# A change to a kernel

A Trainium2 kernel in raw Bass. Each change is traced through the code before it is run; then its result is given, and at the end why.

## The inputs

From the reference program:

~~~python
D_MODEL = 1024
BATCH = 1
SEQ = 512
DEPTH = 1
HEAD_DIM = 64
MIX_WIDTH = D_MODEL
NSA_WIDTH = MIX_WIDTH // 2
DSA_WIDTH = MIX_WIDTH - NSA_WIDTH
NSA_HEADS = NSA_WIDTH // HEAD_DIM
NSA_KV_HEADS = 2
NSA_KV_W = NSA_KV_HEADS * HEAD_DIM
DSA_HEADS = DSA_WIDTH // HEAD_DIM
DSA_KV_HEADS = 2
DSA_KV_W = DSA_KV_HEADS * HEAD_DIM
IDX_HEADS = 4
IDX_DIM = 64
CMP_BLOCK = 32
CMP_STRIDE = 16
CMP_HIDDEN = 256
SEL_BLOCK = 64
SEL_TOPN = 16
WINDOW = 512
DSA_TOPK_MAX = 256
ROPE_THETA = 10000.0
EPS = 1e-6
Q_BLOCK = 128
SEL_Q_BLOCK = 64
NEG = -1e30
FORCE = 1e6
ATTN_SCALE = HEAD_DIM ** -0.5
IN_WIDTHS = (NSA_WIDTH, NSA_KV_W, NSA_KV_W, NSA_KV_W, NSA_KV_W, NSA_KV_W, NSA_KV_W,
             3 * NSA_HEADS, NSA_WIDTH,
             DSA_WIDTH, DSA_KV_W, DSA_KV_W, IDX_HEADS * IDX_DIM, IDX_DIM, IDX_HEADS, DSA_WIDTH)
IN_COLS = sum(IN_WIDTHS)
DEPTH_2 = 2
LRU_WIDTH = D_MODEL
LRU_BLOCKS = 8
LRU_BLOCK_W = LRU_WIDTH // LRU_BLOCKS
CONV_W = 4
LRU_C = 8.0
MLA_HEADS = 8
def setup_inputs(seed=0):
    out = dict(first_inputs(seed))
    for name, value in second_inputs(seed + 1).items():
        if name != "x":
            out[name + "_2"] = value
    return out
def setup_inputs(seed=0):
    import zlib
    import numpy as np
    out = dict(_drawn_inputs(seed))
    spreads = {}
    factors = {'norm_gain': 8.0,
     'nsa_q_gain': 8.0,
     'nsa_kc_gain': 31.504,
     'nsa_ks_gain': 8.0,
     'nsa_kw_gain': 8.0,
     'cmp_pe_k': 8.0,
     'cmp_k_b1': 29.639,
     'cmp_pe_v': 12.041,
     'cmp_v_b1': 64.0,
     'dsa_q_gain': 8.0,
     'dsa_k_gain': 8.0,
     'conv_b_2': 200.0,
     'lru_ba_2': 200.0,
     'lru_bx_2': 200.0,
     'q_norm_g_2': 64.0,
     'kv_norm_g_2': 64.0,
     'final_norm_g_2': 143.72,
     'b_ada_2': 7.228,
     'conv_w_2': 7.153,
     'lru_wa_2': 64.0,
     'lru_wx_2': 22.332,
     'lru_a_param_2': 64.0,
     'w_ffn_in_2': 8.0,
     'w_ffn_out_2': 8.0}
    for name, (base, spread) in spreads.items():
        noise = np.random.default_rng([zlib.crc32(name.encode()), seed]).standard_normal(out[name].shape)
        drawn = base * np.exp(spread * noise) if base else spread * noise
        out[name] = __import__('jax').numpy.asarray(drawn.astype(out[name].dtype))
    for name, factor in factors.items():
        out[name] = (out[name] * factor).astype(out[name].dtype)
    return out
~~~

## The kernel

This version passes the check below. Parts that the changes do not touch are left out, as marked.

~~~python
import math
from contextlib import ExitStack
import numpy as np
import concourse.bass as bass
from concourse import mybir
ALU = mybir.AluOpType
ACT = mybir.ActivationFunctionType
F32 = mybir.dt.float32
F32R = mybir.dt.float32r
BF16 = mybir.dt.bfloat16
I32 = mybir.dt.int32
AX_X = mybir.AxisListType.X
P = 128
D = 1024
KD = D // P
S = 512
NT = S // P
HEADS = 8
DH = 64
HALF = DH // 2
NCMP = 32
# ... lines 22 to 24 left out
Q_RANK, KV_RANK = 256, 128
# ... lines 26 to 34 left out
RAW_RING = 7
SPLIT_RING = 4
# ... lines 37 to 116 left out
MODS = mod_points()
PB_ADA, PCONV_W, PCONV_B, PBA, PBX, PA, PQG, PKVG, PCOLS = 0, 48, 80, 88, 96, 104, 112, 114, 115
# ... lines 119 to 125 stand in the diff
)
UNITS1 = [(b, h % 4, h // 4, qt) for h in range(HEADS) for b in (0, 1) for qt in range(NT)]
UNITS1 += [(2, h % 4, h // 4, qt) for h in range(HEADS) for qt in range(NT)]
NSA_UNITS = 2 * HEADS * NT
RING1, T_LAG1, O_LAG1 = 8, 6, 8
GROUPS1 = len(UNITS1) // NT
def group_at(u):
    v = u - O_LAG1
    return v // NT if v >= 0 and v % NT == NT - 1 else None
def pair_of(e):
    return e // 4 if e < NSA_UNITS // NT else 4 + (e - NSA_UNITS // NT) // 2
def pair_units(c):
# ... lines 138 to 157 stand in the diff
    return NT * list(HEAD_GROUPS).index(g) + tt
def cmp_tile(u, step):
    return CMP_START.index(u - step) if u - step in CMP_START else None
# ... lines 161 to 163 left out
def program(nc, a, known):
    note = {}
    with ExitStack() as ctx:
        base = (nc.sbuf_base + 63) // 64 * 64
        KB = 1024
        def at(name, shape, dt, off):
            return nc.alloc_sbuf_tensor_at(name, shape, dt, offset=base + int(off))
        X = at("X", [P, KD, S], F32, 0)
        HH = at("HH", [P, KD, S], F32R, 16 * KB)
        HL = at("HL", [P, KD, S], F32R, 32 * KB)
        RAW = [at(f"RAW{i}", [P, 1024], F32, (48 + 4 * i) * KB) for i in range(RAW_RING)]
        split0 = 48 + 4 * RAW_RING
        WH = [at(f"WH{i}", [P, 1024], F32R, (split0 + 8 * i) * KB) for i in range(SPLIT_RING)]
        WL = [at(f"WL{i}", [P, 1024], F32R, (split0 + 4 + 8 * i) * KB) for i in range(SPLIT_RING)]
# ... lines 178 to 205 left out
        def w(name, shape, dt, kb):
            return at(name, shape, dt, W0 + kb * KB)
        G = {1: w("G1", [P, NT, 512], F32, 0), 2: w("G2", [P, NT, 512], F32, 8),
             3: w("G3", [P, NT, 512], F32, 16)}
        VC = w("VC", [P, NT, 128], F32, 22)
        VZ = w("VZ", [P, NT, 13 * DH], F32, 24)
# ... lines 212 to 217 left out
        KC2 = w("KC2", [P, 2, 544], F32, 52)
        CA = w("CA", [P, 16, 2 * NCMP], F32, 56.25)
# ... lines 220 to 226 stand in the diff
        CS1 = w("CS1", [P, 2, NT, HALF], F32, 71.25)
        TMP = w("TMP", [P, 2, S], F32, 72.25)
# ... lines 229 to 236 left out
        cscmp = w("cscmp", [P, 2, HALF], F32, 91.125)
        cmask = w("cmask", [P, NT, NCMP], F32, 91.375)
# ... lines 239 to 250 stand in the diff
        YA = w("YA", [P, KD, S], F32, 0)
        YH = w("YH", [P, KD, S], F32R, 0)
# ... lines 253 to 261 left out
        KPH = w("KPH", [P, S], F32R, 52)
        KPL = w("KPL", [P, S], F32R, 54)
# ... lines 264 to 270 left out
        KVR = w("KVR", [P, NT, 448], F32, 72)
# ... lines 272 to 288 left out
        sem = {name: ctx.enter_context(nc.semaphore(name)) for name in SEMAPHORES}
        step = sem["step"]
        count = dict.fromkeys(SEMAPHORES, 0)
        def mark(name, *key, by=1):
            count[name] += by
            note[(name,) + key] = count[name]
            return by
        def value(*key):
            if known and key not in known:
                raise KeyError(key)
            return known.get(key, 1)
# ... lines 300 to 311 left out
        def hi(key):
            return WH[WSLOT[key] % SPLIT_RING]
        def lo(key):
            return WL[WSLOT[key] % SPLIT_RING]
        def bank_of(*key):
            return bank[known.get(("bank",) + key, 0)]
# ... lines 318 to 321 left out
        def scale_of(tag):
# ... lines 323 to 328 stand in the diff
            return x[:, c, :].rearrange("p (t q) -> p t q", t=NT)
        block = ctx.enter_context(nc.Block())
        @block.sync
        def _(sp):
# ... lines 333 to 366 left out
        def _(pool):
# ... lines 368 to 413 left out
            def add_ada(k):
                i = k[2]
                acc = accumulator(0, i // 8)
                pool.wait_ge(sem["pool_set"], max(1, count["pool_set"]))
# ... lines 418 to 431 left out
            nc.gpsimd.memset(TKM[:], 0.0).then_inc(sem["pool_set"], mark("pool_set", "tkm"))
            nc.gpsimd.memset(VBLK[:], 0.0).then_inc(sem["pool_set"], mark("pool_set", 0))
            nc.gpsimd.memset(KC2[:], 0.0).then_inc(sem["pool_set"], mark("pool_set", 1))
            nc.gpsimd.memset(VZ[:], 0.0).then_inc(sem["pool_set"], mark("pool_set", "vz"))
# ... lines 436 to 439 left out
            for kv in range(2):
                pass_through(("p1", (4, 2)[kv], 3))
                pool.wait_ge(sem["consts"], value("consts", "all"))
                pool.wait_ge(sem["read_act"], value("read_act", "tc", kv))
                if kv:
                    pool.wait_ge(sem["full"], value("full", "hid", 0))
                for i in range(2):
                    src = KC2[:, :, 16 * i:16 * i + 16 * NCMP].rearrange(
                        "p g (c b t) -> p b g c t", b=8, t=2)[:, :, :, :, 0]
                    nc.gpsimd.tensor_tensor(
                        CA[:, 8 * i:8 * i + 8, :].rearrange("p b (g c) -> p b g c", g=2), src,
                        pe2[:, kv, 8 * i:8 * i + 8].rearrange("p (b o q) -> p b o q", o=1, q=1).broadcast_to(
# ... lines 452 to 462 stand in the diff
                pool.wait_ge(sem["p_inv"], value("p_inv", v))
                p_, over = PR[v % RING1][:, 0:n], COEF1[:, v % 16:v % 16 + 1]
                if br == 2:
                    ins = nc.gpsimd.tensor_scalar(p_, p_, over, ones[:, 0:1], ALU.mult, ALU.mult)
                else:
                    col = 3 * (4 * g + j) + 1 + br
                    ins = nc.gpsimd.tensor_scalar(p_, p_, over, gate[:, qt, col:col + 1], ALU.mult, ALU.mult)
                ins.then_inc(sem["p_pool"], mark("p_pool", v))
                if v - 1 in ATT_ADA:
                    pass_to(SLOT[("ada", 0, ATT_ADA.index(v - 1))] + 1)
# ... lines 473 to 478 stand in the diff
                    pass_through(("o1", O1_PASS.index(v)), 0)
# ... lines 480 to 486 left out
        def _(act):
            split_next = [0]
            def split_through(key, ahead=SPLIT_RING - 1):
                last = min(WSLOT[key] + ahead, len(WEIGHTS) - 1)
                while split_next[0] <= last:
# ... lines 492 to 495 left out
                    nc.scalar.activation(hi(k)[:], raw(k)[:], ACT.Copy).then_inc(sem["w_hi"], mark("w_hi", *k))
                    split_next[0] += 1
            def evict(dst, *key, func=ACT.Copy, **kw):
                act.wait_ge(sem["full"], value("full", *key))
                b = bank_of(*key)
                n = int(np.prod(dst.shape[1:]))
                return nc.scalar.activation(dst, b[0:dst.shape[0], 0:n], func, **kw).then_inc(
                    sem["read_act"], mark("read_act", *key))
# ... lines 504 to 519 left out
            def norm_hi(tag, tmp, shift):
# ... lines 521 to 524 left out
                for k in range(KD):
# ... lines 526 to 532 left out
                    ins = nc.scalar.activation(HH[:, k, :], tmp[:, k % 2, :], ACT.Identity, bias=shift[:, k:k + 1])
                    ins.then_inc(sem["h_hi"], mark("h_hi", tag, k))
# ... lines 535 to 542 left out
            act.wait_ge(sem["pool_set"], value("pool_set", "tkm"))
# ... lines 544 to 547 left out
                    sem["h_hi"], mark("h_hi", "n1", k))
# ... lines 549 to 570 left out
                sem["lru_par"], mark("lru_par", 0))
            act.wait_ge(sem["lru_par"], value("lru_par", 0))
            nc.scalar.activation(lt[:, 1], lt[:, 0], ACT.Exp, scale=-1.0).then_inc(
                sem["lru_par"], mark("lru_par", 1))
            split_through(("p1", 1, 3), 0)
            def evict_group(g):
                split_through(("p1", g, 3), 0 if g in (2, 3, 6) else SPLIT_RING - 1)
                if g == 4:
                    act.wait_ge(sem["pool_set"], value("pool_set", "vz"))
                if g == 0:
                    act.wait_ge(step, value("rstd", "n1"))
                for tt in range(NT):
                    act.wait_ge(sem["full"], value("full", "p1", g, tt))
# ... lines 584 to 590 left out
                            sem["read_act"], mark("read_act", "p1", g, tt))
# ... lines 592 to 604 left out
                                sem["read_act"], mark("read_act", "p1", g, tt))
                        else:
                            evict(G[g][:, tt, :], "p1", g, tt, func=ACT.Identity, scale=rstd)
                    else:
                        act.wait_ge(sem["iscore"], value("iscore", 3, 3))
                        if tt == NT - 1:
                            act.wait_ge(sem["topk"], value("topk", 2))
                        evict(Z[:, tt, (g - 5) * 512:(g - 4) * 512], "p1", g, tt, func=ACT.Silu, scale=rstd)
            def relus(qt):
                n = (qt + 1) * P
                for h in range(1, 4):
                    if qt > 1:
                        act.wait_ge(sem["iscore"], value("iscore", qt - 1, h))
                    evict(RELU[:, h - 1, 0:n], "idx", qt, h, func=ACT.Relu)
            def shift_in(kv):
                act.wait_ge(sem["full"], value("full", "tc", kv))
                b = bank_of("tc", kv)
                act.wait_ge(sem["pool_set"], value("pool_set", 1))
                if kv:
                    act.wait_ge(sem["ca"], value("ca", 0, 1))
# ... lines 625 to 627 left out
                last.then_inc(sem["read_act"], mark("read_act", "tc", kv))
            evict_group(0)
            act.wait_ge(sem["lru_w"], value("lru_w"))
            nc.scalar.activation(lt[:, 3], lt[:, 2], ACT.Ln).then_inc(sem["lru_par"], mark("lru_par", 2))
# ... lines 632 to 646 left out
            for kv in range(2):
                evict(HIDT[:, kv].rearrange("p c t -> p (c t)"), "ht", kv)
            evict(CK[0:2 * NCMP, 0, :], "co", 0)
            act.wait_ge(sem["full"], value("full", "co", 1))
            b = bank_of("co", 1)
            act.wait_ge(sem["pool_set"], value("pool_set", 0))
            for g in range(2):
                for r in range(4):
                    last = nc.scalar.activation(VBLK[32 * r:32 * r + 32, g, DH * r:DH * r + DH],
                                                b[32 * g:32 * g + 32, 0:DH], ACT.Copy)
# ... lines 657 to 675 stand in the diff
                k = ("ada", 0, i)
                cb, row = divmod(i, 8)
# ... lines 678 to 682 left out
                    act.wait_ge(sem["gated_in"], value("gated_in", 0, KD - 1))
                nc.scalar.activation(dst, raw(k)[:], ACT.Identity, scale=vec1[:, 2 * KD + row:2 * KD + row + 1]).then_inc(
# ... lines 685 to 697 stand in the diff
                v = u - T_LAG1
                if v >= 0 and mover(v) == "read_act":
                    e, qt = divmod(v, NT)
# ... lines 701 to 707 stand in the diff
                    n = (UNITS1[u][3] + 1) * P
                    act.wait_ge(sem["nmax"], value("nmax", 1, u))
                    if u >= RING1:
                        act.wait_ge(sem["full"], value("full", "t", 1, u - RING1))
                    act.wait_ge(sem["full"], value("full", "s", 1, u))
                    b = bank_of("s", 1, u)
# ... lines 714 to 719 stand in the diff
                    nc.scalar.activation(PC[:, qt % 2], PC[:, qt % 2], ACT.Exp).then_inc(
                        sem["cmp_exp"], mark("cmp_exp", qt))
                qt = cmp_tile(u, CMP_MOVE)
                if qt is not None:
                    act.wait_ge(sem["full"], value("full", "ct", qt))
                    nc.scalar.activation(PTC[:, :, qt * P:(qt + 1) * P],
                                         bank_of("ct", qt)[:, 0:256].rearrange("p (g q) -> p g q", g=2),
                                         ACT.Copy).then_inc(sem["read_act"], mark("read_act", "ct", qt))
                if u in MIX_HI:
                    mix_hi(MIX_HI[u])
# ... lines 730 to 734 left out
            for layer in range(LAYERS):
# ... lines 736 to 755 left out
                            sem["mult"], mark("mult", L, n))
                for q in range(4):
                    split_through(("xl", L, 2 * q + L))
                    for n in (2 * q, 2 * q + 1):
# ... lines 760 to 762 left out
                            act.wait_ge(sem["full"], value("full", "li", L, n - 2))
                        nc.scalar.activation(XCH[:, n % 2, :], XC[:, n, :], ACT.Copy).then_inc(
# ... lines 765 to 774 left out
                            act.wait_ge(sem["read_dve"], value("read_dve", "kvq", L, NT - 1))
                        evict(LI[:, n % 4, :], "li", L, n, func=ACT.Sigmoid, bias=vec(PBX + n))
                        act.wait_ge(sem["read_act"], value("read_act", "lr", L, n))
# ... lines 778 to 793 left out
                    act.wait_ge(sem["full"], value("full", "tc2", L, i))
# ... lines 795 to 798 left out
                act.wait_ge(sem["full"], value("full", "tc2", L, 3))
# ... lines 800 to 813 left out
                    act.wait_ge(sem["full"], value("full", "tq", L, h))
                    if h >= 2:
                        act.wait_ge(sem["full"], value("full", "s", 2 + L, 4 * (h - 2) + 3))
# ... lines 817 to 824 left out
                            act.wait_ge(sem["full"], value("full", "o", 2 + L, h - 2))
                        act.wait_ge(sem["full"], value("full", "t", 2 + L, v))
# ... lines 827 to 831 left out
                            sem["read_act"], mark("read_act", "t", 2 + L, v))
# ... lines 833 to 837 left out
                            act.wait_ge(sem["full"], value("full", "t", 2 + L, u - RING))
                        act.wait_ge(sem["full"], value("full", "s", 2 + L, u))
# ... lines 840 to 843 left out
                            sem["read_act"], mark("read_act", "s", 2 + L, u))
# ... lines 845 to 860 left out
                            act.wait_ge(sem["full"], value("full", "s", 2 + L, 4 * (h - 1) + 3))
# ... lines 862 to 882 left out
                                sem["read_act"], mark("read_act", "fg", L, 0))
# ... lines 884 to 898 left out
        def _(dve):
# ... lines 900 to 905 left out
            def ada_one():
                k = ada_list[ada_next[0]]
                _, layer, i = k
# ... lines 909 to 912 left out
                if r == 0:
                    if cb >= 2 and (layer, cb) != (0, MLA_CB + 2):
                        dve.wait_ge(sem["full"], value("full", "mod", layer, cb - 2, 1))
                    elif cb < 2 and layer:
                        dve.wait_ge(sem["full"], value("full", "mod", layer - 1, ADA // 8 - 2 + cb, 1))
                    ins = V.tensor_scalar(acc, raw(k)[:], c, None, ALU.mult)
                else:
                    dve.wait_ge(sem["ada"], value("ada", layer, i - 1))
                    ins = V.scalar_tensor_tensor(out=acc, in0=raw(k)[:], scalar=c, in1=acc, op0=ALU.mult,
# ... lines 922 to 924 left out
            def mods(key):
                for layer, cb in MODS.get(key, ()):
                    cols = mod[:, layer, 8 * cb:8 * cb + 8]
                    for h in range(2):
                        dve.wait_ge(sem["full"], value("full", "mod", layer, cb, h))
                        b = bank_of("mod", layer, cb, h)
                        V.tensor_reduce(cols[:, 4 * h:4 * h + 4], b[:].rearrange("p (c k) -> p c k", c=4), AX_X,
                                        ALU.add).then_inc(sem["read_dve"], mark("read_dve", "mod", layer, cb, h))
                    dve.wait_ge(sem["read_dve"], value("read_dve", "mod", layer, cb, 1))
# ... lines 934 to 944 left out
            def shift_times(slot, shift, parts, dst):
                dve.wait_ge(landed[ring(slot)], loads(slot))
                for i, (k, col) in enumerate(parts):
                    n = dst.shape[1]
                    src = raw(slot)[:, col:col + n]
                    if k == 0:
                        ins = V.tensor_scalar(dst, src, shift[:, 0:1], None, ALU.mult)
                    else:
                        ins = V.scalar_tensor_tensor(out=dst, in0=src, scalar=shift[:, k:k + 1], in1=dst,
# ... lines 954 to 1007 left out
            def norm(tag, tmp, gain, shift):
                dve.wait_ge(sem["full"], value("full", "ss", tag))
# ... lines 1010 to 1014 left out
                dve.wait_ge(sem["full"], value("full", "rb", tag))
                b = bank_of("rb", tag)
                for k in range(KD + 1):
                    if k < KD:
# ... lines 1019 to 1021 left out
                        ins = V.scalar_tensor_tensor(out=dst, in0=X[:, k, :], scalar=gain[:, k:k + 1], in1=b[:],
                                                     op0=ALU.mult, op1=ALU.mult)
                        ins.then_inc(sem["normed"], mark("normed", tag, k))
                    if k and tag != "fin":
                        dve.wait_ge(sem["h_hi"], value("h_hi", tag, k - 1))
                        ins = V.scalar_tensor_tensor(out=HL[:, k - 1, :], in0=tmp(k - 1), scalar=shift[:, k - 1:k],
# ... lines 1028 to 1055 left out
            def tmp4(i, x4, buf=None):
                _, A, B, _ = x4.shape
# ... lines 1058 to 1078 left out
                dve.wait_ge(sem["cos_sin"], value("cos_sin"))
# ... lines 1080 to 1085 left out
                dve.wait_ge(sem["full"], value("full", "o", 2 + L, h))
# ... lines 1087 to 1097 left out
                dve.wait_ge(sem["h_hi"], value("h_hi", "n1", k))
# ... lines 1099 to 1124 left out
            dve.wait_ge(sem["full"], value("full", "ss", "n1"))
# ... lines 1126 to 1140 left out
            dve.wait_ge(sem["lru_par"], value("lru_par", 1))
            V.tensor_scalar(lt[:, 2], lt[:, 1], 1.0, None, ALU.add).then_inc(sem["lru_w"], mark("lru_w"))
            dve.wait_ge(sem["lru_w"], value("lru_w"))
# ... lines 1144 to 1151 left out
            dve.wait_ge(sem["lru_par"], value("lru_par", 2))
# ... lines 1153 to 1167 left out
                dve.wait_ge(sem["read_act"], value("read_act", "p1", 0, t + 1))
# ... lines 1169 to 1175 left out
            turn = TMP[:, 0, P:2 * P].rearrange("p (t f) -> p t f", t=NT)
# ... lines 1177 to 1210 left out
                dve.wait_ge(sem["read_act"], value("read_act", "p1", 1, 3))
# ... lines 1212 to 1225 left out
                    dve.wait_ge(sem["read_act"], value("read_act", "p1", g, t))
# ... lines 1227 to 1232 left out
            def index_scores(qt):
                n = (qt + 1) * P
                score = scores(qt)
                dve.wait_ge(sem["full"], value("full", "idx", qt, 0))
                b = bank_of("idx", qt, 0)
                V.tensor_scalar(score[:, 0:n], b[:, 0:n], 0.0, gate[:, qt, 24:25], ALU.max, ALU.mult).then_inc(
                    sem["read_dve"], mark("read_dve", "idx", qt, 0))
                dve.wait_ge(sem["read_dve"], value("read_dve", "idx", qt, 0))
                for h in range(1, 4):
                    dve.wait_ge(sem["read_act"], value("read_act", "idx", qt, h))
                    V.scalar_tensor_tensor(out=score[:, 0:n], in0=RELU[:, h - 1, 0:n],
                                           scalar=gate[:, qt, 24 + h:25 + h], in1=score[:, 0:n],
                                           op0=ALU.mult, op1=ALU.add).then_inc(
                        sem["iscore"], mark("iscore", qt, h))
                    dve.wait_ge(sem["iscore"], value("iscore", qt, h))
# ... lines 1248 to 1262 left out
            def topk_mask(qt):
                n = (qt + 1) * P
                V.tensor_scalar(MASKB[:, qt - 1, 0:n], scores(qt)[:, 0:n], TAKEN, NEG, ALU.not_equal, ALU.mult).then_inc(
                    sem["topk"], mark("topk", qt))
                dve.wait_ge(sem["topk"], value("topk", qt))
# ... lines 1268 to 1275 left out
            dve.wait_ge(sem["read_act"], value("read_act", "co", 0))
            C = 2 * NCMP
            c4 = CK[0:C, 0:1, :].rearrange("p a (b d) -> p a b d", b=1)
            V.tensor_tensor(CK[0:C, 1, :], CK[0:C, 0, :], CK[0:C, 0, :], ALU.mult).then_inc(step, 1)
            dve.wait_ge(step, own())
            V.tensor_reduce(kst[0:C, 0, 0:1], CK[0:C, 1, :], AX_X, ALU.add).then_inc(step, 1)
# ... lines 1282 to 1287 left out
            rope(c4, TAB[0:C, 0:1, 0:1, :], TAB[0:C, 1:2, 0:1, :], None,
                 CK[0:C, 1:2, :].rearrange("p a (b d) -> p a b d", b=1),
                 CK[0:C, 2:3, :].rearrange("p a (b d) -> p a b d", b=1))
            V.tensor_scalar(CK[0:C, 0, :], CK[0:C, 0, :], kst[0:C, 1, 0:1], None, ALU.mult).then_inc(step, 1)
            dve.wait_ge(step, own())
# ... lines 1293 to 1302 stand in the diff
                V.tensor_tensor(gated(c), bank_of("oc", c)[:].rearrange("p (t q) -> p t q", t=NT), gated(c),
                                ALU.mult).then_inc(
# ... lines 1305 to 1310 stand in the diff
            nU = len(UNITS1)
            for u in range(nU + O_LAG1):
                if u < nU:
                    n = (UNITS1[u][3] + 1) * P
                    dve.wait_ge(sem["full"], value("full", "s", 1, u))
# ... lines 1316 to 1319 left out
                if 0 <= v < nU:
                    dve.wait_ge(sem["read_act"], value("read_act", "s", 1, v))
                    V.reciprocal(COEF1[:, v % 16:v % 16 + 1], RSUM1[:, v % 16:v % 16 + 1]).then_inc(
                        sem["p_inv"], mark("p_inv", v))
                v = u - T_LAG1
                if 0 <= v < nU and mover(v) == "read_dve":
                    e, qt = divmod(v, NT)
# ... lines 1327 to 1334 stand in the diff
                    mix_low(MIX_LO_DVE[u])
                mods(("att", u))
                if u in TOPK_UNITS:
                    topk_round(3)
                    if u == TOPK_UNITS[-1]:
                        topk_mask(3)
                qt = cmp_tile(u, CMP_MASK)
                if qt is not None:
                    pc = PC[:, qt % 2]
                    if qt >= 2:
                        dve.wait_ge(sem["full"], value("full", "ct", qt - 2))
                    for g in range(2):
                        dve.wait_ge(sem["full"], value("full", "cs", qt, g))
                        b = bank_of("cs", qt, g)
                        V.tensor_tensor(pc[:, 4 * g:4 * g + 4], b[:, 0:P].rearrange("p (h c) -> p h c", c=NCMP),
                                        spread(cmask[:, qt, :], "p (o c) -> p o c", [P, 4, NCMP]), ALU.add).then_inc(
                            sem["read_dve"], mark("read_dve", "cs", qt, g))
                    dve.wait_ge(sem["read_dve"], value("read_dve", "cs", qt, 1))
                    V.tensor_reduce(CST[:, 0, :], pc, AX_X, ALU.max).then_inc(step, 1)
                    dve.wait_ge(step, own())
                    V.tensor_tensor(pc, pc, spread(CST[:, 0, :], "p (h o) -> p h o", [P, 8, NCMP]),
                                    ALU.subtract).then_inc(sem["cmp_shift"], mark("cmp_shift", qt))
# ... lines 1357 to 1375 left out
                dve.wait_ge(sem["full"], value("full", "o1", n))
# ... lines 1377 to 1382 left out
            for layer in range(LAYERS):
# ... lines 1384 to 1388 left out
                    dve.wait_ge(sem["read_act"], value("read_act", "kvq", L, NT - 1))
                else:
                    dve.wait_ge(sem["read_act"], value("read_act", "shift", L))
                    for t in range(NT):
                        dve.wait_ge(sem["full"], value("full", "kvq", L, t))
# ... lines 1394 to 1396 left out
                            sem["read_dve"], mark("read_dve", "kvq", L, t))
                    dve.wait_ge(sem["read_dve"], value("read_dve", "kvq", L, NT - 1))
# ... lines 1399 to 1413 left out
                def latent_turns():
                    for t in range(NT):
                        V.tensor_scalar(KVR[:, t, 0:Q_RANK], KVR[:, t, 0:Q_RANK], kst[:, 1, t:t + 1], None, ALU.mult)
                        ins = V.tensor_scalar(KVR[:, t, Q_RANK:384], KVR[:, t, Q_RANK:384],
# ... lines 1418 to 1429 left out
                def conv(n):
                    dve.wait_ge(sem["full"], value("full", "xl", L, n))
# ... lines 1432 to 1436 left out
                    for d in range(1, 4):
                        ins = V.scalar_tensor_tensor(out=xc[:, d:S], in0=b[:, 0:S - d],
# ... lines 1439 to 1514 left out
                for rows in (slice(0, DH), slice(DH, P)):
                    ins = V.tensor_tensor(KPL[rows, :], b[0:DH, :], KPH[0:DH, :].bitcast(F32), ALU.subtract)
# ... lines 1517 to 1583 left out
                for half in range(2):
# ... lines 1585 to 1612 left out
                    for n in range(KD):
# ... lines 1614 to 1616 left out
                        ins = V.scalar_tensor_tensor(out=X[:, n, :], in0=b[:],
# ... lines 1618 to 1634 left out
        def _(pe):
# ... lines 1636 to 1647 left out
            def last_reader(key):
                kind = key[0]
# ... lines 1650 to 1680 left out
            def dense_pair(keys, tag):
# ... lines 1682 to 1684 left out
                for k in range(KD):
# ... lines 1686 to 1692 left out
                    for i, key in enumerate(keys):
                        w_hi, _ = wpair(key, k * P, P)
# ... lines 1695 to 1727 left out
            def tokens(kind, slots, width, x, between=None):
                b = []
                for s, slot in enumerate(slots):
# ... lines 1731 to 1737 left out
                    for i, (tt, c) in enumerate(order):
# ... lines 1739 to 1743 left out
                            h_hi, h_lo = x(k)
# ... lines 1745 to 1756 left out
            def turn(key, srcs, rows=P):
                b = claim(*key)
                for tt, src in enumerate(srcs):
                    k = src.shape[0]
                    last = nc.tensor.transpose(b[0:rows, tt * k:(tt + 1) * k], src, ident[0:k, 0:k])
                full(last, *key)
# ... lines 1763 to 1826 left out
            def hidden(kv):
                pe.wait_ge(sem["ca"], value("ca", kv, 1))
# ... lines 1829 to 1844 left out
            pe.wait_ge(step, value("roped", 0))
# ... lines 1846 to 1849 left out
            pe.wait_ge(sem["read_act"], value("read_act", "p1", 1, 3))
# ... lines 1851 to 1855 left out
            pe.wait_ge(sem["read_act"], value("read_act", "p1", 4, 3))
# ... lines 1857 to 1866 left out
            for kv in range(2):
# ... lines 1868 to 1871 left out
                                            stop=(c == 1))
# ... lines 1873 to 1898 stand in the diff
                slot = ("o1", n)
# ... lines 1900 to 1906 left out
                    used(slot)
# ... lines 1908 to 1925 stand in the diff
                    pe.wait_ge(sem["cmp_p"], value("cmp_p", qt))
# ... lines 1927 to 1932 left out
                if u < nU:
# ... lines 1934 to 1941 stand in the diff
                        last = nc.tensor.matmul(b[:, 0:n], identb[:], MASKB[:, qt - 1, 0:n], start=False,
# ... lines 1943 to 1947 left out
                if 0 <= v < nU:
                    pe.wait_ge(sem["p_pool"], value("p_pool", v))
                    b = claim("t", 1, v)
                    for kb in range(UNITS1[v][3] + 1):
# ... lines 1952 to 1955 left out
                if e is not None:
                    br, j, g, _ = UNITS1[NT * e]
                    c = pair_of(e)
                    first, end = pair_units(c)
                    for name in ("read_act", "read_dve"):
# ... lines 1961 to 1963 left out
                    if NT * e == first:
                        pair_bank[c] = claim("oc", c, fixed=6 + c % 2)
# ... lines 1966 to 1972 stand in the diff
                    if c >= 4 and NT * e + NT - 1 == end:
                        note[("full", "oc", c)] = count["full"]
                for c in range(4):
                    if u == pair_done(c):
                        if c == 0:
                            pe.wait_ge(sem["read_act"], value("read_act", "ct", NT - 1))
                        full(nc.tensor.matmul(pair_bank[c][:], VBLK[:, c // 2, P * (c % 2):P * (c % 2) + P],
                                              PTC[:, c // 2, :], start=False, stop=True), "oc", c)
                for n, k0, k1 in O1_PARTS.get(u, ()):
# ... lines 1982 to 2143 left out
def lay_out(v):
    A = {k: np.asarray(x) for k, x in v.items()}
# ... lines 2146 to 2149 left out
    def rows(w):
# ... lines 2151 to 2253 left out
~~~

## The check

Each version is built for the chip and then run in the instruction-level simulator with its race detector on. The run must end, and the outputs must be finite and agree with the reference within bounds. A version can fail by a data race, a semaphore race, a deadlock, NaN or inf, wrong values, a read of memory that it has not written, or a refusal by the build. The simulator fills memory that was never written with NaN and refuses most reads of bytes that still belong to an earlier tile.

## Change 1, to the kernel above

~~~diff
--- before.py
+++ after.py
@@ -119,7 +119,7 @@
 G_Q, G_KC, G_KS, G_KW, G_QD, G_KD, G_ONE, G_ROWS = 0, 1, 2, 3, 4, 5, 6, 7
 SEMAPHORES = (
     "step", "consts", "x_in0", "x_in1", "x_in2", "x_in3", "x_in4", "w0_in", "w0_lo", "gain_in", "passed", "normed", "stored", "ada", "w_hi", "square", "sq_added", "n1_added", "norm_consts", "head_sq", "head_sq_read", "ada_scaled", "ada_sum", "pool_set",
-    "read_act", "full", "ca", "read_dve", "p_inv", "p_pool", "mix_lo", "h_hi", "lru_par", "lru_w", "topk", "iscore", "cos_sin",
+    "read_act", "full", "ca", "read_dve", "p_inv", "p_pool", "mix_lo", "stack_hi", "h_hi", "lru_par", "lru_w", "topk", "iscore", "cos_sin",
     "cmp_shift", "cmp_exp", "nmax", "mix_hi", "x_new", "conv", "xc_hi", "tanh", "lru_a", "one_aa", "mult",
     "ya_gated", "c_hi", "y_full", "y_hi", "hid", "hid_hi", "x_half", "h_lo", "yb", "y_lo", "cmp_p", "xc_lo",
     "p_norm", "hid_lo", "w_used", "gated_in", "rot_hi", "u_hi", "u_lo", "u_used", "shift_mul", "scaled",
@@ -138,20 +138,27 @@
     first = 16 * c if c < 4 else NSA_UNITS + 8 * (c - 4)
     return first, first + (16 if c < 4 else 8) - 1
 def pair_done(c):
-    return pair_units(c)[1] + O_LAG1 + (3 if c < 4 else 0)
+    return pair_units(c)[1] + O_LAG1 + (10 if c < 4 else 0)
 def mover(v):
     return "read_dve" if v >= 20 and v % NT == 0 else "read_act"
-MIX_HI = {66: 0, 69: 1, 72: 2, 79: 3, 97: 4, 98: 5, 99: 6}
-MIX_LO_POOL = {66: 0, 69: 1, 72: 2, 78: 3}
-MIX_LO_DVE = {98: 4, 99: 5, 100: 6}
-O1_PASS = (76, 82, 90)
+MIX_HI = {66: 0, 69: 1, 72: 2, 83: 3, 85: 4, 89: 5, 97: 6}
+MIX_LO_POOL = {70: 0, 73: 1, 77: 2, 86: 3, 89: 4, 92: 5}
+MIX_LO_DVE = {98: 6}
+O1_PASS = (76, 82)
 O1_PARTS = {101: ((0, 0, 3),), 102: ((0, 3, 5),), 103: ((0, 5, 7), (1, 0, 7), (0, 7, 8), (1, 7, 8))}
-GATE_TURN = 2
-O1_SPLITS = (75, 80, 88)
-CMP_START = (2, 6, 10, 14)
+GATE_TURN = {14 + 6 * c: c for c in range(KD)}
+TURNS = {5: ("tqn", 1), 8: ("tqn", 2), 11: ("tqn", 3), 13: ("tkc",)}
+TURNS.update({38 + 6 * j: ("tqd", j) for j in range(4)})
+CONVERT = {0: (("tk", 0, 1),), 1: (("tqn", 0, 1),), 2: (("tk", 1, 0),), 3: (("tk", 1, 1), ("tk", 2, 0)),
+           4: (("tk", 2, 1),), 13: (("tkc",),)}
+CONVERT.update({5 + 3 * (j - 1) + g: (("tqn", j, g),) for j in range(1, 4) for g in range(2)})
+CONVERT.update({38 + 6 * j + g: (("tqd", j, g),) for j in range(4) for g in range(2)})
+KEY_SLOT = (0, 1, 3)
+O1_SPLITS = (75, 80, 101)
+CMP_START = (15, 19, 23, 27)
 CMP_MASK, CMP_EXP, CMP_NORM, CMP_TURN, CMP_MOVE = 0, 1, 2, 5, 5
 TOPK_FIRST = 7
-TOPK_UNITS = tuple(range(20, 64, 5))
+TOPK_UNITS = tuple(range(28, 64, 4))
 assert TOPK_FIRST + len(TOPK_UNITS) == TOPK // 8
 HEAD_GROUPS = {1: 384, 2: 512, 3: 512}
 def head_square(g, tt):
@@ -220,7 +227,7 @@
         HID = w("HID", [P, 2, CMP_HID], F32, 60.25)
         HIDT = w("HIDT", [P, 2, 2, 2 * NCMP], F32, 62.25)
         CK = w("CK", [P, 3, DH], F32, 63.25)
-        KCT = w("KCT", [P, NCMP], F32, 64)
+        KCS = w("KCS", [P, 2, 2, NCMP], F32R, 62.25)
         VBLK = w("VBLK", [P, 2, 256], F32, 64.25)
         MASKB = w("MASKB", [P, 3, S], BF16, 66.25)
         TAB = w("TAB", [P, 2, NT, DH], F32, 69.25)
@@ -239,12 +246,9 @@
         cvalid = w("cvalid", [P, NT], F32, 91.875)
         TKM = w("TKM", [P, 8], F32, 91.9375)
         PTC = w("PTC", [P, 2, S], F32, 58)
-        PT1 = w("PT1", [P, 2, NT, S], F32, 8)
+        PT1 = (at("PT1a", [P, NT, S], F32, (split0 + 16) * KB), w("PT1b", [P, NT, S], F32, 8))
         RSUM1 = w("RSUM1", [P, 16], F32, 74.5)
         COEF1 = w("COEF1", [P, 16], F32, 74.625)
-        QNT = at("QNT", [P, 4, S], F32, 16 * KB)
-        QDT = at("QDT", [P, 4, S], F32, 24 * KB)
-        KT = at("KT", [P, 6, S], F32, 32 * KB)
         PR = [w(f"PR{i}", [P, S], F32, kb) for i, kb in enumerate((0, 2, 4, 6, 54, 56, 69.25, 72.25))]
         PC = at("PC", [P, 2, 8, NCMP], F32, 44 * KB)
         CST = at("CST", [P, 4, 8], F32, 46 * KB)
@@ -323,6 +327,13 @@
             return sc1[:, int(tag[1]), "mf".index(tag[0]), :]
         def first_square(k):
             return (RELU[:, 0, :], RELU[:, 1, :], TMP[:, 0, :], TMP[:, 1, :])[k % 4]
+        def rows_of(g):
+            return slice(DH * g, DH * g + DH)
+        def query_stack(kind, h):
+            return (HH if kind == "tqn" else HL)[:, h, :]
+        def key_stack(br, g):
+            cols = slice(S * g, S * g + S)
+            return WH[KEY_SLOT[br]][:, cols], WL[KEY_SLOT[br]][:, cols]
         def gated(c):
             return Z[:, :, c * P:(c + 1) * P]
         def chunked(x, c):
@@ -452,11 +463,6 @@
                             [P, 8, 2, NCMP]),
                         ALU.add).then_inc(sem["ca"], mark("ca", kv, i))
             pass_through(("p1", 6, 3), 0)
-            pool.wait_ge(sem["full"], value("full", "p1", 6, NT - 1))
-            for i in range(3):
-                nc.gpsimd.memset(KT[DH:P, 2 * i, :], 0.0)
-                nc.gpsimd.memset(KT[0:DH, 2 * i + 1, :], 0.0).then_inc(sem["pool_set"], mark("pool_set", 2 + i))
-            pool.wait_ge(sem["pool_set"], value("pool_set", 4))
             for v in range(len(UNITS1)):
                 br, j, g, qt = UNITS1[v]
                 n = (qt + 1) * P
@@ -473,6 +479,7 @@
                 if v in MIX_LO_POOL:
                     c = MIX_LO_POOL[v]
                     pool.wait_ge(sem["mix_hi"], value("mix_hi", c))
+                    pool.wait_ge(sem["full"], value("full", "s", 1, NSA_UNITS + 4 * c + 3))
                     nc.gpsimd.tensor_tensor(chunked(HL, c), gated(c), chunked(HH, c).bitcast(F32),
                                             ALU.subtract).then_inc(sem["mix_lo"], mark("mix_lo", c))
                 if v in O1_PASS:
@@ -657,19 +664,26 @@
             last.then_inc(sem["read_act"], mark("read_act", "co", 1))
             evict_group(5)
             evict_group(6)
-            for i in range(3):
-                act.wait_ge(sem["full"], value("full", "tk", i))
-                b = bank_of("tk", i)
-                nc.scalar.activation(KT[0:DH, 2 * i, :], b[0:DH, :], ACT.Copy)
-                nc.scalar.activation(KT[DH:P, 2 * i + 1, :], b[DH:P, :], ACT.Copy).then_inc(
-                    sem["read_act"], mark("read_act", "tk", i))
-            for i in range(4):
-                evict(QNT[:, i, :], "tqn", i)
-            act.wait_ge(sem["full"], value("full", "tkc"))
-            b = bank_of("tkc")
-            nc.scalar.activation(KCT[0:DH, :], b[0:DH, 0:NCMP], ACT.Copy)
-            nc.scalar.activation(KCT[DH:P, :], b[0:DH, NCMP:2 * NCMP], ACT.Copy).then_inc(
-                sem["read_act"], mark("read_act", "tkc"))
+            def stack(kind, *at_):
+                if kind == "tkc":
+                    act.wait_ge(sem["full"], value("full", "tkc"))
+                    b = bank_of("tkc")[0:DH, 0:2 * NCMP].rearrange("p (g c) -> p g c", g=2)
+                    nc.scalar.activation(KCS[0:DH, 0], b, ACT.Copy)
+                    nc.scalar.activation(KCS[DH:P, 0], b, ACT.Copy).then_inc(
+                        sem["stack_hi"], mark("stack_hi", "tkc"))
+                    return
+                i, g = at_
+                act.wait_ge(sem["full"], value("full", kind, i))
+                b = bank_of(kind, i)[rows_of(g), :]
+                if kind == "tk":
+                    k_hi, _ = key_stack(i, g)
+                    nc.scalar.activation(k_hi[rows_of(1 - g), :], b, ACT.Copy)
+                    ins = nc.scalar.activation(k_hi[rows_of(g), :], b, ACT.Copy)
+                else:
+                    ins = nc.scalar.activation(query_stack(kind, 4 * g + i)[rows_of(g), :], b, ACT.Copy)
+                ins.then_inc(sem["stack_hi"], mark("stack_hi", kind, i, g))
+            stack("tk", 0, 0)
+            stack("tqn", 0, 0)
             act.wait_ge(step, value("angles"))
             nc.scalar.activation(cs2[:], cs2[:], ACT.Sin).then_inc(sem["cos_sin"], mark("cos_sin"))
             def scale_ada(i):
@@ -685,13 +699,15 @@
                     sem["ada_scaled"], mark("ada_scaled", i))
             def mix_hi(c):
                 act.wait_ge(sem["read_dve"], value("read_dve", "oc", c))
-                act.wait_ge(sem["full"], value("full", "s", 1, NSA_UNITS - 1 if c < 4 else len(UNITS1) - 1))
+                act.wait_ge(sem["full"], value("full", "s", 1, NSA_UNITS - 1))
                 nc.scalar.activation(chunked(HH, c), gated(c), ACT.Copy).then_inc(sem["mix_hi"], mark("mix_hi", c))
             for u in range(len(UNITS1) + T_LAG1):
                 if u in O1_SPLITS:
+                    if u == O1_SPLITS[2]:
+                        act.wait_ge(sem["full"], value("full", "o", 1, GROUPS1 - 2))
                     split_through(("o1", O1_SPLITS.index(u)), 0)
-                c = u - GATE_TURN - 1
-                if 0 <= c < KD:
+                c = GATE_TURN.get(u - 1)
+                if c is not None:
                     act.wait_ge(sem["full"], value("full", "tz", c))
                     nc.scalar.activation(gated(c), bank_of("tz", c)[:].rearrange("p (t q) -> p t q", t=NT),
                                          ACT.Copy).then_inc(sem["read_act"], mark("read_act", "tz", c))
@@ -701,7 +717,7 @@
                     if e >= 2:
                         act.wait_ge(sem["full"], value("full", "o", 1, e - 2))
                     act.wait_ge(sem["full"], value("full", "t", 1, v))
-                    nc.scalar.activation(PT1[:, e % 2, 0:qt + 1, qt * P:(qt + 1) * P],
+                    nc.scalar.activation(PT1[e % 2][:, 0:qt + 1, qt * P:(qt + 1) * P],
                                          bank_of("t", 1, v)[:, 0:(qt + 1) * P].rearrange("p (k q) -> p k q", k=qt + 1),
                                          ACT.Copy).then_inc(sem["read_act"], mark("read_act", "t", 1, v))
                 if u < len(UNITS1):
@@ -714,6 +730,8 @@
                     nc.scalar.activation(PR[u % RING1][:, 0:n], b[:, 0:n], ACT.Exp, bias=nmax[:, u % 8:u % 8 + 1],
                                          accum_out=RSUM1[:, u % 16:u % 16 + 1]).then_inc(
                         sem["read_act"], mark("read_act", "s", 1, u))
+                for x in CONVERT.get(u, ()):
+                    stack(*x)
                 qt = cmp_tile(u, CMP_EXP)
                 if qt is not None:
                     act.wait_ge(sem["cmp_shift"], value("cmp_shift", qt))
@@ -1293,10 +1311,27 @@
             note[("cmp_key",)] = count["step"]
             for _ in range(TOPK_FIRST):
                 topk_round(3)
-            for i in range(4):
-                dve.wait_ge(sem["full"], value("full", "tqd", i))
-                b = bank_of("tqd", i)
-                V.tensor_copy(QDT[:, i, :], b[:]).then_inc(sem["read_dve"], mark("read_dve", "tqd", i))
+            def stack_low(kind, *at_):
+                dve.wait_ge(sem["stack_hi"], value("stack_hi", kind, *at_))
+                if kind == "tkc":
+                    b = bank_of("tkc")[0:DH, 0:2 * NCMP].rearrange("p (g c) -> p g c", g=2)
+                    for g in range(2):
+                        ins = V.tensor_tensor(KCS[rows_of(g), 1], b, KCS[0:DH, 0].bitcast(F32), ALU.subtract)
+                    ins.then_inc(sem["read_dve"], mark("read_dve", "tkc"))
+                    return
+                i, g = at_
+                b = bank_of(kind, i)[rows_of(g), :]
+                if kind == "tk":
+                    k_hi, k_lo = key_stack(i, g)
+                    for r in range(2):
+                        ins = V.tensor_tensor(k_lo[rows_of(r), :], b, k_hi[rows_of(g), :].bitcast(F32), ALU.subtract)
+                else:
+                    q = query_stack(kind, 4 * g + i)
+                    ins = V.tensor_tensor(q[rows_of(1 - g), :], b, q[rows_of(g), :].bitcast(F32), ALU.subtract)
+                ins.then_inc(sem["read_dve"], mark("read_dve", kind, i, g))
+                note[("read_dve", kind, i)] = count["read_dve"]
+            stack_low("tk", 0, 0)
+            stack_low("tqn", 0, 0)
             def mix_pair_out(c):
                 dve.wait_ge(sem["read_act"], value("read_act", "tz", c))
                 dve.wait_ge(sem["full"], value("full", "oc", c))
@@ -1305,6 +1340,7 @@
                     sem["read_dve"], mark("read_dve", "oc", c))
             def mix_low(c):
                 dve.wait_ge(sem["mix_hi"], value("mix_hi", c))
+                dve.wait_ge(sem["full"], value("full", "s", 1, NSA_UNITS + 4 * c + 3))
                 V.tensor_tensor(chunked(HL, c), gated(c), chunked(HH, c).bitcast(F32), ALU.subtract).then_inc(
                     sem["read_dve"], mark("read_dve", "mix", c))
             pair_at = {pair_done(c) + 1: c for c in range(KD)}
@@ -1327,8 +1363,10 @@
                     dve.wait_ge(sem["full"], value("full", "t", 1, v))
                     if e >= 2:
                         dve.wait_ge(sem["full"], value("full", "o", 1, e - 2))
-                    V.tensor_copy(PT1[:, e % 2, 0, qt * P:(qt + 1) * P], bank_of("t", 1, v)[:, 0:P]).then_inc(
+                    V.tensor_copy(PT1[e % 2][:, 0, qt * P:(qt + 1) * P], bank_of("t", 1, v)[:, 0:P]).then_inc(
                         sem["read_dve"], mark("read_dve", "t", 1, v))
+                for x in CONVERT.get(u, ()):
+                    stack_low(*x)
                 if u in pair_at:
                     mix_pair_out(pair_at[u])
                 if u in MIX_LO_DVE:
@@ -1873,26 +1911,25 @@
                 full(last, "co", kv)
             project(5)
             project(6)
-            pe.wait_ge(step, value("roped", 1))
-            for i in range(3):
-                turn(("tk", i), [G[1][:, tt, i * P:(i + 1) * P] for tt in range(NT)])
-            pe.wait_ge(step, value("roped", 2))
-            for i in range(4):
-                turn(("tqn", i), [G[2][:, tt, i * P:(i + 1) * P] for tt in range(NT)])
-            pe.wait_ge(step, value("cmp_key"))
-            turn(("tkc",), [CK[0:2 * NCMP, 0, :]], rows=DH)
-            pe.wait_ge(step, value("roped", 3))
-            for i in range(4):
-                turn(("tqd", i), [G[3][:, tt, i * P:(i + 1) * P] for tt in range(NT)])
+            def turned(kind, i=0):
+                if kind == "tkc":
+                    pe.wait_ge(step, value("cmp_key"))
+                    turn(("tkc",), [CK[0:2 * NCMP, 0, :]], rows=DH)
+                    return
+                group = {"tk": 1, "tqn": 2, "tqd": 3}[kind]
+                pe.wait_ge(step, value("roped", group))
+                turn((kind, i), [G[group][:, tt, i * P:(i + 1) * P] for tt in range(NT)])
+            turned("tk", 0)
+            turned("tqn", 0)
+            turned("tk", 1)
+            turned("tk", 2)
             nU = len(UNITS1)
-            pe.wait_ge(sem["read_dve"], value("read_dve", "tqd", 3))
             pe.wait_ge(step, value("setup"))
             pe.wait_ge(sem["topk"], value("topk", 2))
-            pe.wait_ge(sem["pool_set"], value("pool_set", 4))
             banks[0] = 6
             def mix_pair(k):
                 if first_use("mix", k):
-                    pe.wait_ge(*((sem["mix_lo"], value("mix_lo", k)) if k < 4 else
+                    pe.wait_ge(*((sem["mix_lo"], value("mix_lo", k)) if k < 6 else
                                  (sem["read_dve"], value("read_dve", "mix", k))))
                 return HH[:, k, :], HL[:, k, :]
             def o1_part(n, k0, k1):
@@ -1908,18 +1945,23 @@
             o1_bank, pair_bank = {}, {}
             for u in range(nU + O_LAG1):
                 mods(("att", u))
-                c = u - GATE_TURN
-                if 0 <= c < KD:
+                if u in TURNS:
+                    turned(*TURNS[u])
+                c = GATE_TURN.get(u)
+                if c is not None:
                     turn(("tz", c), [Z[:, tt, c * P:(c + 1) * P] for tt in range(NT)])
                 qt = cmp_tile(u, 0)
                 if qt is not None:
-                    pe.wait_ge(sem["read_act"], value("read_act", "tkc"))
+                    pe.wait_ge(sem["read_dve"], value("read_dve", "tkc"))
                     for g in range(2):
                         b = claim("cs", qt, g)
                         for j in range(4):
-                            last = nc.tensor.matmul(b[:, j * NCMP:(j + 1) * NCMP],
-                                                    QNT[DH * g:DH * g + DH, j, qt * P:(qt + 1) * P],
-                                                    KCT[DH * g:DH * g + DH, :], start=True, stop=True)
+                            if qt == 0:
+                                pe.wait_ge(sem["read_dve"], value("read_dve", "tqn", j, g))
+                            for part in range(2):
+                                last = nc.tensor.matmul(b[:, j * NCMP:(j + 1) * NCMP],
+                                                        query_stack("tqn", 4 * g + j)[:, qt * P:(qt + 1) * P],
+                                                        KCS[:, part, g, :], start=(part == 0), stop=(part == 1))
                         full(last, "cs", qt, g)
                 qt = cmp_tile(u, CMP_TURN)
                 if qt is not None:
@@ -1934,8 +1976,13 @@
                     br, j, g, qt = UNITS1[u]
                     n = (qt + 1) * P
                     b = claim("s", 1, u)
-                    nc.tensor.matmul(b[:, 0:n], (QNT if br < 2 else QDT)[:, j, qt * P:(qt + 1) * P],
-                                     KT[:, 2 * br + g, 0:n], start=True, stop=False)
+                    kind = "tqn" if br < 2 else "tqd"
+                    if qt == 0:
+                        pe.wait_ge(sem["read_dve"], value("read_dve", "tk", br, g))
+                        pe.wait_ge(sem["read_dve"], value("read_dve", kind, j, g))
+                    for i, part in enumerate(key_stack(br, g)):
+                        nc.tensor.matmul(b[:, 0:n], query_stack(kind, 4 * g + j)[:, qt * P:(qt + 1) * P],
+                                         part[:, 0:n], start=(i == 0), stop=False)
                     if br == 2 and qt:
                         if qt == 3:
                             pe.wait_ge(sem["topk"], value("topk", 3))
@@ -1966,7 +2013,7 @@
                     m = 2 * (2 * br + g) + 1 - j % 2
                     for kb in range(NT):
                         last = nc.tensor.matmul(
-                            pair_bank[c][:, kb * P:S], VZ[:, kb, DH * m:DH * m + P], PT1[:, e % 2, kb, kb * P:S],
+                            pair_bank[c][:, kb * P:S], VZ[:, kb, DH * m:DH * m + P], PT1[e % 2][:, kb, kb * P:S],
                             start=(kb == 0 and NT * e == first),
                             stop=(kb == NT - 1 and c >= 4 and NT * e + NT - 1 == end))
                     full(last, "o", 1, e)
~~~

### Trace

1. The hunks in order.
- `stack_hi` joins SEMAPHORES.
- Schedule tables: `pair_done` +10, MIX_*, O1_*, GATE_TURN, TURNS, CONVERT, KEY_SLOT, CMP_START, TOPK_UNITS.
- KCT becomes F32R `KCS` at 62.25 KB, over HIDT.
- PT1 splits: `PT1a` at split0+16 KB (WH[2]/WL[2]), `PT1b` at W0+8. QNT, QDT, KT go.
- `query_stack` uses HH/HL; `key_stack` uses WH/WL of slots 0, 1, 3.
- Pool: KT memsets and `pool_set` 2 to 4 go; `mix_lo` gains a wait on `full s`.
- ACT: `stack`, `mix_hi` wait, wait before the third o1 split, CONVERT calls.
- DVE: `stack_low`, `mix_low` wait, CONVERT calls.
- PE: `turned` spread into the loop, two-part cs and s matmuls, `k < 6`, PT1 indexing.

2. Units. u<64: h=u//8, br=(u%8)//4, j=h%4, g=h//4. u≥64: br=2, h=(u-64)//4. TOPK_UNITS: range(28,64,4) has 9 entries, as range(20,64,5) had, so the assert holds.

3. Is each stack written before its first read, without a cycle? PE at qt==0 waits `read_dve` for (tk,br,g) and (kind,j,g).
- u=0 needs (tk,0,0), (tqn,0,0): done before the loop.
- u=4 needs (tk,1,0): CONVERT 2.
- u=8, 16, 24 need (tqn,1,0), (tqn,2,0), (tqn,3,0): CONVERT 5, 8, 11, each with its turn at the same PE step.
- u=32 needs (tk,0,1) at 0 and (tqn,0,1) at 1.
- u=64 needs (tk,2,0) at 3 and (tqd,0,0) at 38; u=92 needs (tqd,3,1) at 57.
- cs at u=15 needs tkc (13) and (tqn,3,1) at 12.
Every conversion step is earlier than its consumer. In PE step u the turn is issued before s(u), and ACT converts after its exp(u). These close.

4. Can an early transpose bank be reclaimed before its last read? tk0, tqn0, tk1, tk2 are read by DVE up to steps 0, 1, 3, 4. `note[("read_dve", kind, i)]` is overwritten by the g=1 call, so it names the later read. That read waits `stack_hi`, which follows both ACT copies from that bank. With six banks rotating, s0 and s1 fill two, s2 and s3 would reuse the banks of tk0 and tqn0, needing DVE steps 0 and 1, and tk1 and tk2 on banks 6 and 7 would go to the `oc` claims from u=11 on, past DVE steps 3 and 4. `claim` and `last_reader` are left out. The old tk and tqn readers marked `read_act`, and no hunk touches `last_reader`; whether it finds the new name cannot be settled.

5. Do ACT and DVE meet on one transpose bank? The Trainium skill, page "PSUM — Partial Sum Buffer", states that two engines collide on one bank and one 32-partition quadrant, and run clean on different quadrants. `b = bank_of(kind, i)[rows_of(g), :]`: DVE reads g=0 on partitions 0 to 63 while ACT may read g=1 on 64 to 127. For equal g the `stack_hi` wait orders them. For tkc DVE waits the second ACT copy. No shared quadrant remains.

6. Are the operands legal? `V.tensor_tensor(k_lo[...], b, k_hi[rows_of(g), :]...)` has one PSUM input and one SBUF input on the same start partition, with the output moved by 64. `KPL[rows, :]` has that form. Both s operands and both cs operands are F32R, K=128, N≤512. KCS is 2·2·32·4 = 512 B, from 62.25 to 62.75 KB, inside HIDT and below CK at 63.25.

7. Is the arithmetic right? The query stack holds q_hi on rows g and q_lo on the other rows. k_hi and k_lo are each duplicated on both halves. The two matmuls give (q_hi+q_lo)·k_hi + (q_hi+q_lo)·k_lo. KCS does the same per g. In cs, part 0 starts and part 1 adds before the next j starts, so no open group loses its bits.

8. HH and HL reuse. PE issues the turns after `project(6)`, so `full tk/tqn` follows the projection reads. `mix_hi(c)` overwrites HH[c] after `full s 63`, and the cs matmuls (u≤27) precede that. `mix_lo(c)` overwrites HL[c], the query of DSA head c, after `full s 64+4c+3`: 67, 71, 75, 79, 83, 87 against pool steps 70, 73, 77, 86, 89, 92. DVE c=6 needs s91 at step 98. `mix_hi` steps 83, 85, 89, 97 follow `pair_at` 82, 80, 88, 96. These close.

9. Does G3 collide with PR4/PT1? G3 at W0+16 to 24 KB is read by tqd turns up to u=56, while PT1b covers only 8 to 16 KB. PT1b overlays G2, which the tqn turns read up to u=11. Its first write is e=1, v=4, at step u=10, on ACT since `mover(4)` is `read_act` for v<20.

10. That write in detail. `PT1[1][:, 0:1, 0:128]` covers bytes 0 to 511 of W0+8, which is `G[2][:, 0, 0:128]`, the source of tqn 0 only. That turn is before the loop, and `full t 4` follows it.
- v=5 (step 11) writes kb 0 and 1, columns 128:256: the tqn 1 source (turned at u=5). It waits `full t 5`, PE step 11.
- v=6 writes columns 256:384 (tqn 2, u=8).
- v=7 writes columns 384:512 (tqn 3, u=11), after `full t 7` at PE step 13.
All are ordered behind their turns.

11. PR over G1. PR0 to PR3 sit at W0+0 to 8 KB, which is G1. All tk turns precede s0, and exp waits `full s`. The gate turns read Z only: tz(c) at 14+6c, evicted by 57, and `mix_pair_out(0)` at step 34 needs tz0 at 15.

12. CK against tkc at u=13. CK at 63.25 to 64 KB lies outside PTC (58 to 62 KB) and the PR tiles. PC at 44 to 46 KB is HL chunk 6, and CST at 46 KB is in HL chunk 7. The stacks (tqd,2,1) and (tqd,3,1) write these at steps 51 and 57. The cmp tile qt=3 runs from 27 to 32, and `full tqd 2` (PE 50) follows ct(3) at 32, which waits `cmp_p`. That orders it.

13. Split ring against the key stacks. The first o1 split was at u=75, after the p1 slots; `split_through(("o1",0),0)` at ACT step 75 writes `WH[WSLOT % 4]`. Slot 0 (br 0) was last read at s59 and slot 1 (br 1) at s63, both seen by ACT through exp. Slot 3 is read until s95 and slot 2 holds PT1a. The third split at 101 waits `full o 22`, the last even group, so it fits slot 2. A ring phase of o1 0,1,2 on slots 0,1,2 is consistent with this, but WSLOT is left out. ACT loops to u=101 (96+6 steps), so the split runs. The low-half split of WL is also left out, and O1_PASS lost its third entry.

14. Removed waits. `pool_set 4` guarded only KT. `read_dve tqd 3` is replaced by the per-unit waits. Banks 6 and 7: oc(c+2) is claimed at step 43 for c=0, after `pair_done(0)`=33 and its read at 34. `pair_done(0)` waits `read_act ct 3`, ACT step 32, which is earlier.

15. Weighing. No printed line gives a certain fault. The open points are `last_reader` for the renamed readers and the ring phase, both in unprinted lines; a wrong ring phase would likely show as a race. The riskiest new printed access is the PT1b write over G2 while tqn 3 is still to be turned, closed by `act.wait_ge(sem["full"], value("full", "t", 1, v))` together with the column match in step 10. The forecast is a pass.

Verdict before the run: it passes the check (chance of passing: 57 in 100).

### Result

The version passed the check.

## Why change 1 passed

A near version failed with a data race:

~~~text
RaceCondition: Single-core race (core 0)
READ(G1_89) without proper synchronization with prior op WRITE(PR3_131) which is Pool instruction #70, but this READ is only synchronized with Pool instructions through #69.
[cut]
~~~

From that version to this one (the hunks that bear on the fault; 2 others are left out):

~~~diff
--- before.py
+++ after.py
@@ -139,22 +139,22 @@
     return first, first + (16 if c < 4 else 8) - 1
 def pair_done(c):
-    return pair_units(c)[1] + O_LAG1 + (9 if c < 4 else 0)
+    return pair_units(c)[1] + O_LAG1 + (10 if c < 4 else 0)
 def mover(v):
     return "read_dve" if v >= 20 and v % NT == 0 else "read_act"
-MIX_HI = {66: 0, 69: 1, 72: 2, 82: 3, 84: 4, 89: 5, 97: 6}
-MIX_LO_POOL = {70: 0, 73: 1, 77: 2, 85: 3, 88: 4, 92: 5}
+MIX_HI = {66: 0, 69: 1, 72: 2, 83: 3, 85: 4, 89: 5, 97: 6}
+MIX_LO_POOL = {70: 0, 73: 1, 77: 2, 86: 3, 89: 4, 92: 5}
 MIX_LO_DVE = {98: 6}
 O1_PASS = (76, 82)
 O1_PARTS = {101: ((0, 0, 3),), 102: ((0, 3, 5),), 103: ((0, 5, 7), (1, 0, 7), (0, 7, 8), (1, 7, 8))}
 GATE_TURN = {14 + 6 * c: c for c in range(KD)}
-TURNS = {3: ("tqn", 1), 6: ("tqn", 2), 9: ("tqn", 3), 10: ("tkc",), 33: ("tk", 2)}
+TURNS = {5: ("tqn", 1), 8: ("tqn", 2), 11: ("tqn", 3), 13: ("tkc",)}
 TURNS.update({38 + 6 * j: ("tqd", j) for j in range(4)})
-CONVERT = {0: ("tk", 0, 1), 1: ("tqn", 0, 1), 2: ("tk", 1, 0), 3: ("tk", 1, 1), 4: ("tqn", 1, 0), 5: ("tqn", 1, 1),
-           6: ("tqn", 2, 0), 7: ("tqn", 2, 1), 9: ("tqn", 3, 0), 10: ("tqn", 3, 1), 11: ("tkc",),
-           33: ("tk", 2, 0), 34: ("tk", 2, 1)}
-CONVERT.update({38 + 6 * j + g: ("tqd", j, g) for j in range(4) for g in range(2)})
+CONVERT = {0: (("tk", 0, 1),), 1: (("tqn", 0, 1),), 2: (("tk", 1, 0),), 3: (("tk", 1, 1), ("tk", 2, 0)),
+           4: (("tk", 2, 1),), 13: (("tkc",),)}
+CONVERT.update({5 + 3 * (j - 1) + g: (("tqn", j, g),) for j in range(1, 4) for g in range(2)})
+CONVERT.update({38 + 6 * j + g: (("tqd", j, g),) for j in range(4) for g in range(2)})
 KEY_SLOT = (0, 1, 3)
 O1_SPLITS = (75, 80, 101)
-CMP_START = (13, 17, 21, 25)
+CMP_START = (15, 19, 23, 27)
 CMP_MASK, CMP_EXP, CMP_NORM, CMP_TURN, CMP_MOVE = 0, 1, 2, 5, 5
 TOPK_FIRST = 7
@@ -1923,4 +1923,5 @@
             turned("tqn", 0)
             turned("tk", 1)
+            turned("tk", 2)
             nU = len(UNITS1)
             pe.wait_ge(step, value("setup"))
~~~

It holds because every read of `G[1]` ends before the `PR` ring reuses its bytes. `G1` spans W0+0 to 8 KB, 2 KB per `tt`; `PR0` to `PR3` sit at 0, 2, 4 and 6 KB. `turned("tk", 2)`, the last printed reader, now stands before the unit loop. ScalarE first writes a `PR` tile after `act.wait_ge(sem["full"], value("full", "s", 1, u))`, and Pool scales it later, after `p_inv`. The overlap and the waits come from the code. The Trainium skill, page "PSUM — Partial Sum Buffer", states that matmuls start and complete in program order, so `full s 0` follows the turns.

The near version had `33: ("tk", 2)` in `TURNS`. That transpose reads columns 256:384 of `G[1][:, tt]`. At the top of step 33 PE has likely waited on `p_pool` through unit 26 (32 − `T_LAG1`; that line is left out). Unit 27 has `qt` 3, so Pool rewrites all 512 columns of `PR[27 % 8]`, which is `PR3`. This likely is the message's `WRITE(PR3_131)`, instruction #70, one past #69.

A wait alone would not have cured it (not run): units 2 and 3 had already written over those columns for `tt` 2 and 3. The simulator pass settles nothing about the chip.

The trace in hindsight. Step 11 decided it: "All tk turns precede s0, and exp waits `full s`" is the ordering that the near version lacked. Step 15 ranked the `PT1b` write over `G2` as riskiest; the near run's fault lay in `PR` over `G1`.

Step 4 rested on the left-out `claim` and `last_reader` and guessed the bank rotation. Step 13 rested on the left-out `WSLOT` and low-half split. Step 12's `cmp_p` link passes through left-out lines. Step 6 leaned partly on `KPL[rows, :]` having the same form. The pass settles these doubts for the build and the simulator only: no refusal, race or deadlock arose.

To carry over. When a change spreads transposes from before a loop into the loop's steps, list for each moved read the tiles that share its source bytes and the step of their first write. A source under a ring that the loop fills from step 0 must be read before the first write that reaches its columns.
